# A change to a kernel

A Trainium2 kernel in raw Bass. Each change is traced through the code before it is run; then its result is given, and at the end why.

## The inputs

From the reference program:

~~~python
D_MODEL = 1024
BATCH = 1
SEQ = 128
DEPTH = 1
DEC_BATCH = 1
DEC_SEQ = 2048
PAST_LEN = 128
GRID_W = 64
D_MIX = D_MODEL
D_RNN = D_MIX // 2
D_HY = D_MIX - D_RNN
N_RNN_HEADS = 8
RNN_HEAD_DIM = D_RNN // N_RNN_HEADS
RG_CONV_W = 4
RG_C = 8.0
HY_CONV_W = 3
HY_ORDER = 2
HY_BANDS = 16
HY_EMB = 1 + 2 * HY_BANDS
HY_FH = 64
HY_DECAY_TARGET = 1e-2
HY_DECAY_PCT_SHORT = 0.3
HY_DECAY_PCT_LONG = 1.5
D_FF = ((8 * D_MODEL // 3 + 127) // 128) * 128
FFN_CONV_W = 3
D_IN = 2 * D_RNN + 3 * D_HY
N_MOD = 6
EPS = 1e-6
kernel_name = 'hymba_rglru_hyena_prefix_dit_step'
~~~

The reference program's inputs, by name, type and shape:

~~~text
x_prompt: float32 [1, 128, 1024]
x_sample: float32 [1, 2048, 1024]
state_rglru: float32 [1, 1, 2, 512]
c: float32 [1, 1024]
c_ctx: float32 [1024]
w_ada: float32 [1, 1024, 6144]
b_ada: float32 [1, 6144]
g_norm1: float32 [1, 1024]
g_norm2: float32 [1, 1024]
w_in: float32 [1, 1024, 2560]
rg_conv_w: float32 [1, 4, 512]
rg_conv_b: float32 [1, 512]
rg_gate_w: float32 [1, 2, 2, 8, 64, 64]
rg_gate_b: float32 [1, 2, 2, 512]
rg_a: float32 [1, 2, 512]
hy_conv_w: float32 [1, 3, 1536]
hy_conv_b: float32 [1, 1536]
hf_w1: float32 [1, 33, 64]
hf_b1: float32 [1, 64]
hf_w2: float32 [1, 64, 64]
hf_b2: float32 [1, 64]
hf_w3: float32 [1, 64, 2048]
hf_freq: float32 [1, 2, 64]
hy_bias: float32 [1, 2, 512]
g_rnn_out: float32 [1, 512]
g_hy_out: float32 [1, 512]
w_out: float32 [1, 1024, 1024]
w_up: float32 [1, 1024, 5632]
ffn_conv_w: float32 [1, 3, 3, 2816]
ffn_conv_b: float32 [1, 2816]
w_down: float32 [1, 2816, 1024]
g_final: float32 [1024]
~~~

## The kernel

This version passes the check below. Parts that the changes do not touch are left out, as marked.

~~~python
import math
from contextlib import ExitStack
import numpy as np
import concourse.bass as bass
from concourse import mybir
from concourse.alu_op_type import AluOpType as ALU
F32 = mybir.dt.float32
F32R = mybir.dt.float32r
ACT = mybir.ActivationFunctionType
P = 128
D_MODEL = 1024
KM = D_MODEL // P
# ... lines 13 to 17 left out
CT = D_RNN // P
D_FF = 2816
KF = D_FF // P
HY_BANDS = 16
HY_EMB = 1 + 2 * HY_BANDS
HY_FH = 64
# ... lines 24 to 28 left out
TILE_BLOCKS = [(0, 4), (4, 4), (8, 4), (12, 3), (15, 2)]
TOKEN_BLOCKS = [(first * P, count * P) for first, count in TILE_BLOCKS]
NB = len(TOKEN_BLOCKS)
CTX_AT = SEQ_LAT
TT = T // P
POS_LAT, POS_CTX = 2 * SEQ_LAT, 2 * SEQ_CTX
POS = POS_LAT + POS_CTX
POS_HALF = POS // 2
# ... lines 37 to 46 left out
LAT, CTX = 0, 1
# ... lines 48 to 52 left out
UNITS = ([(kind, n) for ct in range(CT) for kind, n in (("x", ct), ("y", ct), ("h", 2 * ct), ("h", 2 * ct + 1))]
         + [("h", n) for n in range(2 * CT, 3 * CT)])
PAD_AT_LAT, PAD_AT_CTX = 2, 2 + SEQ_LAT + 3
# ... lines 56 to 69 left out
def weight_buffers(sb, sem, zero, tag):
    return {
# ... lines 72 to 77 left out
        "ready": sem(f"{tag}_w_ready"),
        "block_done": sem(f"{tag}_block_done"),
    }
def weight_split(nc, pool, wb, n, u, first=False, free=None):
# ... lines 82 to 86 left out
    nc.gpsimd.tensor_tensor(wb["lo"][:, u], wb["whole"][:], wb["hi"][:, u].bitcast(F32),
                            ALU.subtract).then_inc(wb["ready"], 1)
ADA_CHUNKS, MLP_SLOTS = ADA_EARLY // 512, 4
HOME_AFTER = 4 * CT + 2
LAST_PARTS = [(2, [(0, 1000, 0)]), (4, [(1000, 1880, 1000)]),
# ... lines 92 to 98 left out
def in_proj(nc, sem, d, keep):
    with ExitStack() as ctx:
        def sb(name, shape, dt=F32):
            return ctx.enter_context(nc.sbuf_tensor(name, shape, dt))
# ... lines 103 to 113 left out
        work = sb("softplus_work", [P, 6, 2 * CT])
# ... lines 115 to 170 left out
        squared, mean_ready, root_ready, rstd_ready, row_scaled, turned, value_ready, hi_ready, lo_ready = (
# ... lines 172 to 193 left out
        with nc.Block() as block:
            @block.sync
            def _(sp):
# ... lines 197 to 206 left out
                def load_row(t):
                    if t >= 8:
                        before = next(b for b, (first, count) in enumerate(TILE_BLOCKS) if t - 8 < first + count)
                        sp.wait_ge(turned, KM * before + KM)
# ... lines 211 to 216 left out
                for half in range(2):
                    at = half * HY_FH
                    to, of = slice(at, at + HY_FH), slice(half * POS_HALF, half * POS_HALF + POS_HALF)
                    sp.dma_start(w1[at:at + HY_EMB, to], d["mlp_w1"]).then_inc(mlp_loaded, 16)
                    sp.dma_start(w2[to, to], d["mlp_w2"]).then_inc(mlp_loaded, 16)
# ... lines 222 to 229 left out
                sp.wait_ge(wb["ready"], 1)
# ... lines 231 to 243 left out
                for n in range(N_IN):
# ... lines 245 to 251 left out
                    if n + 2 < N_IN:
                        sp.wait_ge(wb["ready"], n + 2)
# ... lines 254 to 256 left out
                    if n == HOME_AFTER:
# ... lines 258 to 261 left out
                        for way in range(2):
                            half = slice(way * HY_FH, way * HY_FH + HY_FH)
                            to, of = by_position(keep["hidden"][half]), by_position(d["hidden"])
                            sp.dma_start(to[:, 0:32, half], of[:, 0:32, half]).then_inc(home_loaded, 16)
                            sp.dma_start(to[:, 32 + way], of[:, 32 + way]).then_inc(home_loaded, 16)
# ... lines 267 to 273 left out
                early = LAST_PARTS[-2][1][0][1]
                sp.dma_start(d["pre"][pre_slot(*UNITS[N_IN - 1])][:, :early], result[:, :early]).then_inc(parts_stored, 16)
                sp.wait_ge(result_ready, stores_before(N_IN))
                sp.dma_start(d["pre"][pre_slot(*UNITS[N_IN - 1])][:, early:], result[:, early:]).then_inc(result_stored, 16)
# ... lines 278 to 283 left out
            def _(act):
                def evict(n):
                    kind, _ = UNITS[n]
                    if kind == "y":
                        if stores_before(n):
                            act.wait_ge(result_stored, 16 * stores_before(n))
                        for b, (s, w) in enumerate(TOKEN_BLOCKS):
                            act.wait_ge(wb["block_done"], n * NB + b + 1)
                            nc.scalar.activation(result[:, s:s + w], banks[:, b, :w],
                                                 ACT.Gelu_apprx_tanh).then_inc(bank_free, 1)
                        act.wait_ge(bank_free, n * NB + NB)
                        act.sem_inc(result_ready, 1)
                        return
                    if stores_before(n):
                        act.wait_ge(result_ready, stores_before(n))
                    if x_before(n):
                        act.wait_ge(x_ready, x_before(n))
                    for b, (s, w) in enumerate(TOKEN_BLOCKS):
                        act.wait_ge(wb["block_done"], n * NB + b + 1)
                        for at, width, m in segments(s, w):
                            to = at + (PAD_AT_LAT if m == LAT else PAD_AT_CTX - CTX_AT)
                            last = nc.scalar.activation(padded[:, to:to + width], banks[:, b, at - s:at - s + width],
                                                        ACT.Copy)
                        last.then_inc(bank_free, 1)
                def gates(ct, direction):
# ... lines 309 to 314 left out
                    for gate in range(2):
                        at = gb0 + (2 * direction + gate) * CT + ct
                        for b, (s, w) in enumerate(TOKEN_BLOCKS):
                            n = gate_number(ct, direction, gate, b)
                            act.wait_ge(gate_mm, n + 1)
                            if gate == 0:
                                to = root[:, s:s + w]
                            elif direction == 0:
                                to = gated_x[:, s:s + w]
                            else:
                                to = gate_i[:, b % 2, :w]
# ... lines 326 to 377 left out
                def evict_first(i):
# ... lines 379 to 385 left out
                    for at, width, m in segments(s, w):
                        to = at + (PAD_AT_LAT if m == LAT else PAD_AT_CTX - CTX_AT)
# ... lines 388 to 393 left out
                nc.scalar.activation(work[:, 1, :], work[:, 0, :], ACT.Exp).then_inc(act_done, 1)
# ... lines 395 to 431 left out
                act.wait_ge(lo_ready, KM * NB)
# ... lines 433 to 442 left out
            def _(dve):
                own = Steps(dve, tap_done)
                def convolve_last(n):
                    kind, tile = UNITS[n]
# ... lines 447 to 468 left out
                def convolve(n):
                    kind, tile = UNITS[n]
# ... lines 471 to 477 left out
                    for tap in range(first_tap, 4):
# ... lines 479 to 495 left out
                        else:
                            last.then_inc(x_ready if kind == "x" else result_ready, 1)
# ... lines 498 to 555 left out
                def build_pick():
                    for group in range(4):
                        at = ident[:, COND_COLS * group:COND_COLS * group + 2]
                        if group:
                            dve.wait_ge(pick_ready, group)
# ... lines 561 to 584 left out
                def mean(b):
# ... lines 586 to 588 left out
                    nc.vector.tensor_scalar(at, at, 1.0 / D_MODEL, EPS, ALU.mult, ALU.add).then_inc(mean_ready, 1)
# ... lines 590 to 597 left out
                def value(b, k):
# ... lines 599 to 602 left out
                    if n >= 4:
                        dve.wait_ge(lo_ready, n - 3)
# ... lines 605 to 610 left out
                def low(b, k):
                    n = KM * b + k
                    dve.wait_ge(hi_ready, n + 1)
                    nc.vector.tensor_tensor(in_block(xl_first, xl_rest, b, k), by_tile(values(n), b),
                                            in_block(xh_first, xh_rest, b, k).bitcast(F32),
                                            ALU.subtract).then_inc(lo_ready, 1)
# ... lines 617 to 664 left out
            def _(pool):
# ... lines 666 to 696 left out
                pool.wait_ge(wb["ready"], N_IN)
                for n, part in enumerate((upper[:, :33, :HY_FH], upper[:, 32, HY_FH:], lower[:, :32, HY_FH:], lower[:, 33])):
                    nc.gpsimd.memset(part, 0.0).then_inc(filled, 1)
                    pool.wait_ge(filled, FILLED["act_c"] + n + 1)
            @block.tensor
            def _(pe):
                def chunk(c):
# ... lines 704 to 706 left out
                    for k in range(KM):
                        group = k % 4
# ... lines 709 to 749 left out
                def first_product(i, k):
                    u, b = FIRST_UNITS[i]
                    if k == 0:
                        pe.wait_ge(wb["ready"], u + 1)
# ... lines 754 to 759 left out
                    pe.wait_ge(lo_ready, KM * b + k + 1)
                    product(banks[:, i % NB], b, u, [k])
                def unit(n):
                    pe.wait_ge(wb["ready"], n + 1)
# ... lines 764 to 835 left out
CONV_CHAIN = CONV_FIRST + CONV_MIDDLE + CONV_LAST
FILTER_CHAIN = FILTER_FIRST + FILTER_SECOND
# ... lines 838 to 861 left out
def eighths(t, j, apart):
    order = "p (h a b) -> p h a b" if apart else "p (a h b) -> p h a b"
    return t[:, :SEQ_LAT].rearrange(order, h=2, b=32)[:, :, :, 8 * j:8 * j + 8]
def hyena(nc, sem, d, keep, finished):
    with ExitStack() as ctx:
        def sb(name, shape, dt=F32):
            return ctx.enter_context(nc.sbuf_tensor(name, shape, dt))
# ... lines 869 to 909 left out
        def each_turn(engine, batch, both=True):
# ... lines 911 to 916 left out
            for turn in range(2 * CT):
                ct, order = divmod(turn, 2)
                for stage, j in (FIRST_TURN if turn == 0 else BOTH if turn < 2 * CT - 1 else SEND_FIRST + ONLY_CONV):
                    batch(stage, j, ct, order, turn, turn + 1)
        def sends_before(stage, j, turn, f_turn):
            return (f_turn if stage == "f_first" else turn) * 2 + j // 4
        with nc.Block() as block:
            @block.sync
            def _(sp):
# ... lines 926 to 930 left out
                def load_gates(ct, order):
                    sp.dma_start(gates[:], d["pre"][ct + (1 + order) * CT]).then_inc(gates_loaded, 16)
# ... lines 933 to 937 left out
                def batch(stage, j, ct, order, turn, f_turn):
# ... lines 939 to 953 left out
                    elif stage == "bulk_first" and turn:
                        wait_for_turn(turn - 1)
                        if order == 0:
                            store_z(ct - 1)
                        load_gates(ct, order)
                    elif stage == "bulk_last" and ct + 1 < CT:
                        if order == 1:
# ... lines 961 to 974 left out
            def _(pe):
                def batch(stage, j, ct, order, turn, f_turn):
                    if (stage, j) in CONV_CHAIN:
                        at = CONV_CHAIN.index((stage, j))
                        bank = conv_bank[:, at % 4, :]
                        if at >= 4:
                            before, jb = CONV_CHAIN[at - 4]
                            pe.wait_ge(biased if before == "back2" else out[before], turn * BATCHES[before] + jb + 1)
                        elif turn:
                            pe.wait_ge(biased, turn * 4 - 3 + at)
                    elif (stage, j) in FILTER_CHAIN:
                        at = FILTER_CHAIN.index((stage, j))
                        bank = filter_bank[:, at % 3]
                        before, jb = FILTER_CHAIN[at - 3 if at >= 3 else 21 + at]
                        if at >= 3:
                            pe.wait_ge(out[before], f_turn * 8 + (jb + 1))
                            if before == "f_second":
                                pe.wait_ge(re_ready, f_turn * 9 + (jb + 2))
                        elif turn is not None:
                            pe.wait_ge(out[before], f_turn * 8 + (jb - 7))
                            if before == "f_second":
                                pe.wait_ge(re_ready, f_turn * 9 + (jb - 7))
                    four = lambda t: t.rearrange("p (q c) -> p q c", q=4)
                    if stage == "turn_rows":
                        if order == 0:
# ... lines 1000 to 1002 left out
                        for q in range(4):
                            last = pe.transpose(four(bank)[:, q], (v, z)[order][:, 4 * j + q:SEQ_LAT:16], ident[:])
# ... lines 1005 to 1036 left out
                    elif stage == "taps":
                        if j == 0 and f_ct(order, turn, ct):
                            pe.wait_ge(w3_loaded, f_ct(order, turn, ct) * 16)
                        for q in range(4):
                            rt = 4 * j + q
                            last = pe.matmul(four(bank)[:, q], hidden[:, rt * P:rt * P + P],
                                             w3[:, f_order(order, turn)], start=True, stop=True)
# ... lines 1044 to 1055 left out
                    elif stage == "ctx_turn":
                        if order == 0:
# ... lines 1058 to 1061 left out
                        last = pe.transpose(ctx_bank[:, 0, :P], (v, z)[order][:, CTX_AT:T], ident[:])
                    elif stage == "ctx_forward":
                        pe.wait_ge(out["ctx_turn"], turn + 1)
                        pe.wait_ge(out["ctx_taps"], taps_done(turn))
                        for part in range(2):
                            last = pe.matmul(ctx_bank[:, 0, P * part:P * part + P], ctx_fwd[:, 0, part], ctx_rows[:],
                                             start=True, stop=True)
                    elif stage == "ctx_back":
# ... lines 1070 to 1072 left out
                        for part in range(2):
                            last = pe.matmul(ctx_bank[:, 1, :P], ctx_y[:, part], ctx_inv[:, part],
                                             start=(part == 0), stop=(part == 1))
                    elif stage == "ctx_taps":
                        if turn is not None:
                            pe.wait_ge(out["ctx_turn"], turn + 1)
                        for half in range(2):
                            last = pe.matmul(ctx_bank[:, 1, P * half:P * half + P],
                                             hidden[:, POS_LAT + half * P:POS_LAT + half * P + P],
                                             w3[:, f_order(order, turn)], start=True, stop=True)
                    elif stage == "ctx_filter":
# ... lines 1084 to 1088 left out
                        for part in range(2):
                            for half in range(2):
                                last = pe.matmul(ctx_bank[:, 0, P * part:P * part + P], ctx_fwd[:, half, part],
                                                 ctx_taps[:, half], start=(half == 0), stop=(half == 1))
                    elif stage == "ada":
# ... lines 1094 to 1098 left out
                        for k in range(KM):
                            group = k % 4
                            q = slice(COND_COLS * group, COND_COLS * group + COND_COLS)
# ... lines 1102 to 1111 left out
            def _(act):
                def batch(stage, j, ct, order, turn, f_turn):
# ... lines 1114 to 1140 left out
                    elif stage == "second":
# ... lines 1142 to 1146 left out
                        to = swapped[:, j % 2].rearrange("p q c -> p (q c)")
                        nc.scalar.activation(to[0:64], bank[64:128], ACT.Copy)
                        nc.scalar.activation(to[64:128], bank[0:64], ACT.Copy).then_inc(swap_ready, 1)
# ... lines 1150 to 1153 left out
                    elif stage == "f_second":
                        act.wait_ge(mm[stage], f_turn * 8 + j + 1)
                        to = f_re[:, 4 * j:4 * j + 4].rearrange("p q c -> p (q c)")
                        nc.scalar.activation(to[0:64], filtered[0:64], ACT.Copy)
                        last = nc.scalar.activation(to[64:128], filtered[0:64], ACT.Copy).then_inc(re_ready, 1)
# ... lines 1159 to 1187 left out
            def _(pool):
# ... lines 1189 to 1191 left out
                def batch(stage, j, ct, order, turn, f_turn):
# ... lines 1193 to 1198 left out
                    elif stage == "back2":
# ... lines 1200 to 1204 left out
                        nc.gpsimd.tensor_tensor(eighths(z, j, order == 0),
# ... lines 1206 to 1209 left out
            def _(dve):
                def batch(stage, j, ct, order, turn, f_turn):
# ... lines 1212 to 1214 left out
                    bias = params[:, bass.ds(ct + (hb0 + order * CT), 1)]
# ... lines 1216 to 1226 left out
                    elif stage == "back2":
# ... lines 1228 to 1230 left out
                        nc.vector.scalar_tensor_tensor(
                            out=gated[:, j % 2].rearrange("p (m b) -> p m b", b=8),
                            in0=(v, z)[order][:, :SEQ_LAT].rearrange("p (m b) -> p m b", b=32)[:, :, 8 * j:8 * j + 8], scalar=bias,
                            in1=bank.rearrange("p (b m) -> p m b", b=8), op0=ALU.mult, op1=ALU.add).then_inc(biased, 1)
                    elif stage == "taps":
                        if j == 0 and f_ct(order, turn, ct):
                            dve.wait_ge(decay_loaded, f_ct(order, turn, ct) * 16)
# ... lines 1238 to 1242 left out
                    elif stage == "f_second":
# ... lines 1244 to 1246 left out
                        to = flat4(f_im[:, 4 * j:4 * j + 4])
                        nc.vector.tensor_copy(to[64:128], filtered[64:128])
                        last = nc.vector.tensor_scalar(to[0:64], filtered[64:128], -1.0, None, ALU.mult)
# ... lines 1250 to 1262 left out
                    elif stage == "ctx_forward":
                        dve.wait_ge(mm[stage], turn + 1)
                        u_re, u_im = ctx_bank[:, 0, 0:P], ctx_bank[:, 0, P:2 * P]
                        for part, (p, q, op) in enumerate(((0, 1, ALU.subtract), (1, 2, ALU.add))):
                            done = turn * 4 + 2 * part
                            nc.vector.tensor_tensor(ctx_y[:, part], u_re, ctx_f[:, p], ALU.mult)
                            nc.vector.tensor_tensor(ctx_tmp[:, part], u_im, ctx_f[:, q], ALU.mult).then_inc(ctx_step, 1)
                            dve.wait_ge(ctx_step, done + 1)
                            last = nc.vector.tensor_tensor(ctx_y[:, part], ctx_y[:, part], ctx_tmp[:, part], op)
# ... lines 1272 to 1274 left out
                    elif stage == "ctx_back":
                        dve.wait_ge(mm[stage], turn + 1)
                        dve.wait_ge(gates_loaded, turn * 16 + 16)
                        nc.vector.scalar_tensor_tensor(out=ctx_tmp[:, 0], in0=(v, z)[order][:, CTX_AT:], scalar=bias,
# ... lines 1279 to 1299 left out
def f_order(order, turn):
    return 0 if turn is None else 1 - order
def f_ct(order, turn, ct):
    return 0 if turn is None else ct + order
# ... lines 1304 to 1306 left out
UP_BLOCKS = [(0, 4), (4, 4), (8, 4), (12, 3), (15, 2)]
def spread_columns(pe, bank, column, ident, tiles):
    for n in range(tiles):
        last = pe.matmul(bank[:, n * P:n * P + P], column(n).broadcast_to([P, P]), ident[:], start=True, stop=True)
    return last
DOWN_ORDER = [TT - 1] + list(range(TT - 1))
# ... lines 1313 to 1327 stand in the diff
        m["h"] = sb("down_h", [P, 3, DOWN_WIDE])
        m["hh"], m["hl"] = sb("down_h_hi", [P, 2, DOWN_WIDE], F32R), sb("down_h_lo", [P, 2, DOWN_WIDE], F32R)
        m["gated"] = sb("down_gated", [P, 512])
# ... lines 1331 to 1346 stand in the diff
    column, gate, gain, h, hh, hl, gated = (memory[q] for q in ("column", "gate", "gain", "h", "hh", "hl", "gated"))
    banks = up["banks"]
    w_loaded = [sem(f"down_w_loaded{slot}") for slot in range(3)]
    h_loaded = [sem(f"down_h_loaded{slot}") for slot in range(3)]
    x_loaded = [sem(f"down_x_loaded{slot}") for slot in range(4)]
    stored = [sem(f"y_stored{slot}") for slot in range(4)]
    w_hi, w_ready, h_hi, h_ready, k_done, tile_done, half_done, sum_ready = (sem("down_" + q) for q in (
        "w_hi", "w_ready", "h_hi", "h_ready", "k_done", "tile_done", "half_done", "sum_ready"))
    gate_loaded, gain_loaded, gate_done, added, squared, mean_ready, root_ready, rstd_ready, result_ready = (
        sem("down_" + q) for q in ("gate_loaded", "gain_loaded", "gate_done", "added", "squared", "mean_ready",
                                   "root_ready", "rstd_ready", "result_ready"))
    steps = [(g, k) for g in range(len(DOWN_GROUPS)) for k in range(KF)]
    work = [down_work(g) for g in range(len(DOWN_GROUPS))]
    LAST = TT - 1
    def x(slot):
# ... lines 1362 to 1369 stand in the diff
        first, count = DOWN_ORDER[DOWN_GROUPS[g][0]], len(DOWN_GROUPS[g])
        if g == 0:
            return [(0, (TT - 1) * P, P), (P, 0, 2 * P)]
        return [(0, first * P, count * P)]
    def width(g):
        return len(DOWN_GROUPS[g]) * P
    def h_count(slot, n):
        return 16 * sum(len(tokens(steps[i][0])) for i in range(slot, n + 1, 3))
    def wait_for_step(engine, n):
        g, k = steps[n]
        if k == KF - 1:
            engine.wait_ge(tile_done, DOWN_GROUPS[g][-1] + 1)
        else:
            engine.wait_ge(k_done, n + 1 - g)
# ... lines 1384 to 1400 stand in the diff
            sp.dma_start(x(i % 4), d["x1"][DOWN_ORDER[i]]).then_inc(x_loaded[i % 4], 16)
        def load_gate(m):
            sp.dma_start(gate[:], d["gate_rows"][m].unsqueeze(0).broadcast_to([P, D_MODEL])).then_inc(gate_loaded, 16)
# ... lines 1404 to 1418 stand in the diff
        sp.wait_ge(up["gate_rows_stored"], 32)
# ... lines 1420 to 1435 stand in the diff
            if k in work[g]["store"]:
                store(work[g]["store"][k])
            if k in work[g]["load"]:
                load_x(work[g]["load"][k])
        for half in range(2):
            cols = slice(512 * half, 512 * half + 512)
# ... lines 1442 to 1445 left out
    def tensor(pe):
        def tile(n, at):
            g, k = steps[n]
            i = DOWN_GROUPS[g][at]
            if k == 0:
                if i == 0:
                    pe.wait_ge(up["gate_out"], KF * NB + 2)
                elif i < 4:
                    pe.wait_ge(up["factor_free"], (KF - 1) * NB + 2 * i - 1)
                else:
                    pe.wait_ge(gate_done, 2 * (i - 4) + 2)
                if i >= 6 and i % 3 == 0:
                    pe.wait_ge(squared, i - 3)
            for half in range(2):
                cols = slice(512 * half, 512 * half + 512)
                for j, (v, part) in enumerate(((hh, 0), (hh, 1), (hl, 0))):
                    last = pe.matmul(bank(i, half), v[:, n % 2, at * P:at * P + P], weights(k, part)[:, cols],
                                     start=(k == 0 and j == 0), stop=(k == KF - 1 and j == 2))
                if i == LAST and k == KF - 1 and half == 0:
                    last.then_inc(half_done, 1)
            if k == KF - 1:
                last.then_inc(tile_done, 1)
            elif at == len(DOWN_GROUPS[g]) - 1:
                last.then_inc(k_done, 1)
# ... lines 1470 to 1489 stand in the diff
            act.wait_ge(up["block_done"], 2 * KF * NB)
        if k == W_LAST:
            act.wait_ge(up["h_stored"], 16 * (KF + 1))
        nc.scalar.activation(weights(k, 0), x(k % 3), ACT.Copy).then_inc(w_hi, 1)
    def h_high(act, n):
        g = steps[n][0]
        act.wait_ge(h_loaded[n % 3], h_count(n % 3, n))
        if n >= 2:
            wait_for_step(act, n - 2)
        nc.scalar.activation(hh[:, n % 2, :width(g)], h[:, n % 3, :width(g)], ACT.Copy).then_inc(h_hi, 1)
    def scalar(act):
        def square(i):
            act.wait_ge(added, 2 * (3 * (i // 3) + 3) if i < DOWN_GROUPS[-2][0] else 2 * i + 2)
            if i:
                act.wait_ge(result_ready, i)
            nc.scalar.activation(spare(i), x(i % 4), ACT.Square, accum_out=column[:, 0:1]).then_inc(squared, 1)
        def root(i):
            act.wait_ge(mean_ready, i + 1)
            nc.scalar.activation(column[:, 0:1], column[:, 0:1], ACT.Sqrt).then_inc(root_ready, 1)
        for k in range(2, KF):
            split_w(act, k)
            h_high(act, k)
        for n in range(KF, len(steps)):
            g, k = steps[n]
            h_high(act, n)
            if k in work[g]["square"]:
                square(work[g]["square"][k])
            if k in work[g]["root"]:
                root(work[g]["root"][k])
        for half in range(2):
# ... lines 1520 to 1523 left out
            nc.scalar.activation(bank(LAST + 1, half), x(LAST % 4)[:, cols], ACT.Square,
                                 accum_out=column[:, half:half + 1]).then_inc(squared, 1)
        root(LAST)
    def low_part(engine, ready, n):
        w = width(steps[n][0])
        ready.wait_ge(h_hi, n + 1)
        engine.tensor_tensor(hl[:, n % 2, :w], h[:, n % 3, :w], hh[:, n % 2, :w].bitcast(F32),
                             ALU.subtract).then_inc(h_ready, 1)
    def gpsimd_early(pool):
        for k in range(2):
            pool.wait_ge(w_hi, k + 1)
            nc.gpsimd.tensor_tensor(weights(k, 1), x(k % 3), weights(k, 0).bitcast(F32), ALU.subtract).then_inc(w_ready, 1)
            low_part(nc.gpsimd, pool, k)
    def vector(dve):
        def split_w(k):
            dve.wait_ge(w_hi, k + 1)
            if k == 2:
                dve.wait_ge(w_ready, k)
            nc.vector.tensor_tensor(weights(k, 1), x(k % 3), weights(k, 0).bitcast(F32), ALU.subtract).then_inc(w_ready, 1)
        def evict(i):
            if i < LAST:
                dve.wait_ge(tile_done, i + 1)
            if i < 2:
                dve.wait_ge(gate_loaded, 16 * (i + 1))
            dve.wait_ge(x_loaded[i % 4], 16 * (i // 4 + 1))
            for half in range(2):
                cols = slice(512 * half, 512 * half + 512)
                if i or half:
                    dve.wait_ge(added, 2 * i + half)
                if i == LAST:
                    dve.wait_ge((half_done, tile_done)[half], (1, i + 1)[half])
                nc.vector.tensor_tensor(gated[:], bank(i, half), gate[:, cols], ALU.mult).then_inc(gate_done, 1)
                dve.wait_ge(gate_done, 2 * i + half + 1)
                nc.vector.tensor_tensor(x(i % 4)[:, cols], x(i % 4)[:, cols], gated[:], ALU.add).then_inc(added, 1)
        def mean(i):
            dve.wait_ge(squared, i + 1)
            nc.vector.tensor_scalar(column[:, 0:1], column[:, 0:1], 1.0 / D_MODEL, EPS, ALU.mult, ALU.add)\
              .then_inc(mean_ready, 1)
        def reciprocal(i):
            dve.wait_ge(root_ready, i + 1)
            nc.vector.reciprocal(column[:, 0:1], column[:, 0:1]).then_inc(rstd_ready, 1)
            dve.wait_ge(rstd_ready, i + 1)
        def scale(i):
            reciprocal(i)
            if i == 0:
                dve.wait_ge(gain_loaded, 16)
            nc.vector.scalar_tensor_tensor(out=x(i % 4), in0=x(i % 4), scalar=column[:, 0:1], in1=gain[:],
                                           op0=ALU.mult, op1=ALU.mult).then_inc(result_ready, 1)
        for k in range(2, KF):
            split_w(k)
            if k == 2:
                dve.wait_ge(h_ready, k)
            low_part(nc.vector, dve, k)
        for n in range(KF, len(steps)):
            g, k = steps[n]
            low_part(nc.vector, dve, n)
            if k in work[g]["evict"]:
                evict(work[g]["evict"][k])
            if k in work[g]["mean"]:
                mean(work[g]["mean"][k])
            if k in work[g]["scale"]:
                scale(work[g]["scale"][k])
        evict(LAST)
        dve.wait_ge(squared, LAST + 2)
        nc.vector.tensor_tensor(column[:, 0:1], column[:, 0:1], column[:, 1:2], ALU.add).then_inc(sum_ready, 1)
        dve.wait_ge(sum_ready, 1)
        mean(LAST)
        reciprocal(LAST)
        for half in range(2):
# ... lines 1593 to 1599 stand in the diff
    memory = down_memory(nc)
    with ExitStack() as ctx:
        def sb(name, shape, dt=F32):
            return ctx.enter_context(nc.sbuf_tensor(name, shape, dt))
        row = D_MODEL
        xh_first, xl_first = (sb(q + "_first", [P, DIRECT, KM, P], F32R) for q in ("xh2", "xl2"))
# ... lines 1606 to 1612 left out
        wb = weight_buffers(sb, sem, keep["zero"], "up")
# ... lines 1614 to 1640 left out
        x_stored = [sem(f"x1_stored{u}") for u in range(3)]
# ... lines 1642 to 1646 left out
        hi_ready, lo_ready = sem("up_x_hi_ready"), sem("up_x_lo_ready")
        gate_rows_stored = sem("gate_rows_stored")
        line_filled, grid_filled, tap_done = sem("line_filled"), sem("grid_filled"), sem("up_tap_done")
        gate_out, factor_free, conv_ready, gelu_ready, h_ready, h_stored = (
            sem("up_" + q) for q in ("gate_out", "factor_free", "conv_ready", "gelu_ready", "h_ready", "h_stored"))
# ... lines 1652 to 1673 left out
        down = ffn_down(nc, down_sem, d, keep, memory, {
            "banks": banks, "h": h[:], "lo_ready": lo_ready, "x_stored": x_stored, "h_ready": h_ready, "h_stored": h_stored,
            "block_done": wb["block_done"], "gate_out": gate_out, "factor_free": factor_free,
            "gate_rows_stored": gate_rows_stored})
        with nc.Block() as block:
            @block.sync
            def _(sp):
                def load_w(k):
                    if k >= 2:
                        sp.wait_ge(out_w_ready, k - 1)
                    sp.dma_start(w_whole[:, k % 2], d["w_out"][k]).then_inc(out_w_loaded[k % 2], 16)
# ... lines 1685 to 1690 left out
                def load_x(t):
                    if t >= 3:
                        sp.wait_ge(x_scaled, t - 2)
                        sp.wait_ge(x_stored[t % 3], 16 * (t // 3))
                    sp.dma_start(x[:, t % 3], d["x_rows"][t]).then_inc(x_loaded[t % 3], 16)
                def store_x(t):
                    sp.wait_ge(added, t + 1)
                    sp.dma_start(d["x1"][t], x[:, t % 3]).then_inc(x_stored[t % 3], 16)
# ... lines 1699 to 1706 left out
                def load_xn(t):
                    n = t - DIRECT
                    if n >= 4:
                        sp.wait_ge(hi_ready, t - 3)
                        sp.wait_ge(lo_ready, t - 3)
                    elif n % 2:
                        s = 14 + n // 2
                        sp.wait_ge(x_scaled, s + 1)
                        sp.wait_ge(x_stored[s % 3], 16 * (s // 3 + 1))
# ... lines 1716 to 1719 left out
                load_w(0)
                load_o(0)
                load_w(1)
                load_o(1)
                for k in range(2, KM):
                    load_w(k)
                    if k < 5:
                        load_x(k - 2)
                for t in range(TT + 1):
# ... lines 1729 to 1742 left out
                                         mod[:, GATE2:GATE2 + KM, m],
                                         allow_slow_non_contiguous=True).then_inc(gate_rows_stored, 16)
                    if t == 8:
                        sp.dma_start(wb["whole"][:], d["w_up"][0]).then_inc(wb["loaded"], 16)
                    if t == 11:
                        sp.wait_ge(wb["ready"], 1)
# ... lines 1749 to 1760 stand in the diff
                def split_w(k):
                    act.wait_ge(out_w_loaded[k % 2], 16 * (k // 2 + 1))
                    nc.scalar.activation(w_hi[:, k], w_whole[:, k % 2], ACT.Copy,
                                         scale=params[:, go0 + k:go0 + k + 1]).then_inc(out_w_hi, 1)
                def split_o(t):
                    if t < TT:
# ... lines 1767 to 1796 left out
                def lower(t):
# ... lines 1798 to 1801 left out
                    elif t >= 4:
                        act.wait_ge(lo_ready, t - 3)
# ... lines 1804 to 1817 left out
                def tile(f, early=None):
                    for b in range(NB):
                        act.wait_ge(wb["block_done"], block_count(f, GATE, b))
                        start = UP_BLOCKS[b][0] * P
                        for at, width, m in block_parts(b):
                            bank = factor_bank[:, 1] if isinstance(f, int) and f == b == 0 else gate_bank[:, b % 2]
                            source = bank[:, at - start:at - start + width]
                            if m == LAT:
                                y = at // GRID_W + 1
                                last = nc.scalar.activation(grid[:, y:y + width // GRID_W, 1:1 + GRID_W],
                                                            source.rearrange("p (y x) -> p y x", x=GRID_W), ACT.Copy)
# ... lines 1829 to 1836 stand in the diff
                split_o(0)
                for k in range(1, KM):
                    split_w(k)
                    if k == 3:
                        root_o(0)
                act.wait_ge(gate_spread, 2)
# ... lines 1843 to 1867 left out
                with act.Fori(1, KF - 1) as f:
                    tile(f)
                tile(KF - 1, down["scalar_early"])
                down["scalar"](act)
            @block.gpsimd
            def _(pool):
# ... lines 1874 to 1901 left out
                with pool.Fori(2, KF) as pair:
                    for u in range(2):
                        weight_split(nc, pool, wb, pair * 2 + u, u)
                down["gpsimd_early"](pool)
            @block.tensor
            def _(pe):
# ... lines 1908 to 1924 left out
                def accumulate(t, which_half, n):
                    a = 4 * t + 2 * which_half + n
                    if a >= 5:
                        before, i = divmod(a - 5, 4)
                        if i < 2:
                            pe.wait_ge(r_out, 2 * before + i + 1)
                        else:
                            pe.wait_ge(h_out, 2 * before + i - 1)
# ... lines 1933 to 1935 left out
                    for k in range(4 * which_half, 4 * which_half + 4):
                        if t == 0:
                            pe.wait_ge(out_w_ready, k + 1)
                        for j, (left, right) in enumerate(((oh, w_hi), (oh, w_lo), (ol, w_hi))):
# ... lines 1940 to 1942 left out
                def product(out, b, u):
# ... lines 1944 to 1946 left out
                    for k in range(KM):
                        for j, (weight, value, rest) in enumerate(parts):
# ... lines 1949 to 1972 left out
                pe.wait_ge(wb["ready"], 2)
                for unit, b in FIRST_BLOCKS:
                    pe.wait_ge(lo_ready, sum(UP_BLOCKS[b]))
# ... lines 1976 to 1990 left out
                with pe.Fori(1, KF) as f:
                    pe.wait_ge(wb["ready"], f * 2 + 1)
                    gates(f, 0)
                    pe.wait_ge(wb["ready"], f * 2 + 2)
# ... lines 1995 to 1997 left out
                down["tensor"](pe)
            @block.vector
            def _(dve):
                def split_w(k):
                    dve.wait_ge(out_w_hi, k + 1)
                    nc.vector.scalar_tensor_tensor(out=w_lo[:, k], in0=w_whole[:, k % 2],
                                                   scalar=params[:, go0 + k:go0 + k + 1], in1=w_hi[:, k].bitcast(F32),
                                                   op0=ALU.mult, op1=ALU.subtract).then_inc(out_w_ready, 1)
                def mean_o(t):
                    if t < TT:
                        at = columns_o[:, t % 2]
                        dve.wait_ge(o_summed, t + 1)
                        nc.vector.tensor_scalar(at, sums, 2.0 / D_MODEL, EPS, ALU.mult, ALU.add).then_inc(o_mean, 1)
# ... lines 2011 to 2015 left out
                def rstd_x(t):
                    dve.wait_ge(x_squared, t + 1)
                    nc.vector.tensor_scalar(columns_x[:], columns_x[:], 1.0 / D_MODEL, EPS, ALU.mult, ALU.add)\
# ... lines 2019 to 2046 left out
                def low(t):
                    dve.wait_ge(hi_ready, t + 1)
                    nc.vector.tensor_tensor(in_tile(xl_first, xl_rest, t), normed(t),
                                            in_tile(xh_first, xh_rest, t).bitcast(F32),
                                            ALU.subtract).then_inc(lo_ready, 1)
# ... lines 2052 to 2054 left out
                for k in range(KM):
                    split_w(k)
# ... lines 2057 to 2079 left out
                dve.sem_inc(h_stored, 16)
                def tile(f):
                    own = Steps(dve, tap_done, f * (len(taps) - 1))
                    dve.wait_ge(gate_out, f * NB + (2 + NB))
                    dve.wait_ge(h_stored, f * 16 + 16)
                    for n, (dy, dx) in enumerate(taps):
                        weight = params[:, bass.ds(f + (fw0 + n * KF), 1)]
                        y = h[:, :SEQ_LAT].rearrange("p (y x) -> p y x", x=GRID_W)
                        window = grid[:, dy:dy + GRID_H, dx:dx + GRID_W]
                        if n == 0:
                            last = nc.vector.tensor_scalar(y, window, weight, params[:, bass.ds(f + fb0, 1)],
                                                           ALU.mult, ALU.add)
                        else:
                            last = nc.vector.scalar_tensor_tensor(out=y, in0=window, scalar=weight, in1=y,
                                                                  op0=ALU.mult, op1=ALU.add)
                        if dy == 1:
                            y, window = h[:, CTX_AT:], line[:, dx:dx + SEQ_CTX]
                            if dx == 0:
                                last = nc.vector.tensor_scalar(y, window, weight, params[:, bass.ds(f + fb0, 1)],
                                                               ALU.mult, ALU.add)
                            else:
                                last = nc.vector.scalar_tensor_tensor(out=y, in0=window, scalar=weight, in1=y,
                                                                      op0=ALU.mult, op1=ALU.add)
                        if n < len(taps) - 1:
                            own.done(last)
                            own.wait()
                        else:
                            last.then_inc(conv_ready, 1)
                    dve.wait_ge(gelu_ready, f + 1)
                    for b in reversed(range(NB)):
                        s, w = UP_BLOCKS[b][0] * P, UP_BLOCKS[b][1] * P
                        dve.wait_ge(wb["block_done"], block_count(f, FACTOR, b))
                        nc.vector.tensor_tensor(h[:, s:s + w], h[:, s:s + w], factor_bank[:, b, :w],
                                                ALU.mult).then_inc(factor_free, 1)
                    dve.wait_ge(factor_free, f * NB + NB)
                    dve.sem_inc(h_ready, 1)
                tile(0)
                with dve.Fori(1, KF) as f:
                    tile(f)
                down["vector"](dve)
# ... lines 2120 to 2128 left out
    first, filter_first = np.zeros((2, 32, 2, 32, 2, 2)), np.zeros((64, 2, 32, 2, 2))
# ... lines 2130 to 2192 left out
def build(nc, d):
    with ExitStack() as ctx:
# ... lines 2195 to 2200 left out
        keep = {name: ctx.enter_context(nc.sbuf_tensor(name, shape, F32)) for name, shape in (
# ... lines 2202 to 2205 left out
        keep["filled"] = ctx.enter_context(nc.semaphore("filled"))
        home_life = ExitStack()
        for name, shape in (("home", [P, 2 * POS]), ("w3", [P, 2, P]), ("f_first_t", [P, P])):
            keep[name] = home_life.enter_context(nc.sbuf_tensor(name, shape, F32))
# ... lines 2210 to 2227 left out
def units(w, order=None):
    k, n = w.shape
    u = w.reshape(k // P, P, n // P, P).transpose(2, 1, 0, 3)
    return np.ascontiguousarray(u if order is None else u[order])
def layout(x_prompt, x_sample, state_rglru, c, c_ctx, w_ada, b_ada, g_norm1, g_norm2, w_in, rg_conv_w, rg_conv_b,
           rg_gate_w, rg_gate_b, rg_a, hy_conv_w, hy_conv_b, hf_w1, hf_b1, hf_w2, hf_b2, hf_w3, hf_freq, hy_bias,
           g_rnn_out, g_hy_out, w_out, w_up, ffn_conv_w, ffn_conv_b, w_down, g_final):
    f32 = np.float32
    first_column = {"x": 0, "y": CT, "h": 2 * CT}
    order_in = [first_column[kind] + n for kind, n in UNITS]
# ... lines 2238 to 2248 left out
    first, filter_first, second, back1, back2 = latent_tables()
    ctx_forward, ctx_back = context_tables()
    feats, decay = filter_tables()
    up = units(w_up[0])
# ... lines 2253 to 2288 left out
~~~

## The check

Each version is built for the chip and then run in the instruction-level simulator with its race detector on. The run must end, and the outputs must be finite and agree with the reference within bounds. A version can fail by a data race, a semaphore race, a deadlock, NaN or inf, wrong values, a read of memory that it has not written, or a refusal by the build. The simulator fills memory that was never written with NaN and refuses most reads of bytes that still belong to an earlier tile.

## Change 1, to the kernel above

~~~diff
--- before.py
+++ after.py
@@ -1313,15 +1313,16 @@
 DOWN_GROUPS = [range(s, s + 3) for s in range(0, TT - 2, 3)] + [range(TT - 2, TT - 1), range(TT - 1, TT)]
 DOWN_WIDE = 3 * P
 W_EARLY, W_LAST = 2, KF - 6
+EARLY_HIDDEN = 3
 def down_memory(nc):
     with ExitStack() as ctx:
         def sb(name, shape, dt=F32):
             return ctx.enter_context(nc.sbuf_tensor(name, shape, dt))
-        m = {"w_last": sb("down_w_last", [P, KF - W_LAST, 2, D_MODEL], F32R), "column": sb("down_column", [P, 2])}
+        m = {"w_last": sb("down_w_last", [P, 2, KF - W_LAST, D_MODEL], F32R), "column": sb("down_column", [P, 2])}
         sb("down_gap", [P, 462])
         m["x_three"] = sb("down_x", [P, 3, D_MODEL])
-        m["w_early"] = sb("down_w_early", [P, W_EARLY, 2, D_MODEL], F32R)
-        m["w_mid"] = sb("down_w", [P, W_LAST - W_EARLY, 2, D_MODEL], F32R)
+        m["w_early"] = sb("down_w_early", [P, 2, W_EARLY, D_MODEL], F32R)
+        m["w_mid"] = sb("down_w", [P, 2, W_LAST - W_EARLY, D_MODEL], F32R)
         m["gate"], m["gain"] = sb("down_gate", [P, D_MODEL]), sb("down_gain", [P, D_MODEL])
         m["x_fourth"] = sb("down_x_fourth", [P, D_MODEL])
         sb("down_gap_high", [P, 16])
@@ -1331,16 +1332,18 @@
     return m
 def down_work(g):
     kinds = ("evict", "square", "mean", "root", "scale", "store", "load")
+    first = {KF - 1: DOWN_GROUPS[g][0]} if len(DOWN_GROUPS[g]) == 3 else {}
     if g == 0:
-        return {kind: {} for kind in kinds}
+        return {kind: first if kind == "evict" else {} for kind in kinds}
     before = DOWN_GROUPS[g - 1]
     if len(DOWN_GROUPS[g]) == 3:
-        at = ((0, 1, 2), (3, 4, 5), (3, 4, 5), (3, 4, 5), (3, 4, 5), (6, 8, 10), (11, 13, 15))
+        at = ((0, 1), (3, 4, 5), (3, 4, 5), (3, 4, 5), (3, 4, 5), (6, 8, 10), (11, 13, 15))
     elif len(before) == 3:
-        at = ((0, 3, 6), (8, 12, 16), (9, 13, 17), (10, 14, 18), (11, 15, 19), (14, 18, 21), (19,))
+        at = ((0, 3), (8, 12, 16), (9, 13, 17), (10, 14, 18), (11, 15, 19), (14, 18, 21), (19,))
     else:
         at = ((1,), (3,), (4,), (5,), (6,), (9,), ())
     work = {kind: dict(zip(steps, before)) for kind, steps in zip(kinds, at)}
+    work["evict"] = dict(zip(at[0], before[-len(at[0]):])) | first
     work["load"] = {k: before[0] + 4 + n for n, k in enumerate(at[-1]) if before[0] + 4 + n < TT}
     return work
 def ffn_down(nc, sem, d, keep, memory, up):
@@ -1362,8 +1365,8 @@
         return memory["x_three"][:, slot] if slot < 3 else memory["x_fourth"][:]
     def weights(k, part):
         if k < W_EARLY:
-            return memory["w_early"][:, k, part]
-        return memory["w_mid"][:, k - W_EARLY, part] if k < W_LAST else memory["w_last"][:, k - W_LAST, part]
+            return memory["w_early"][:, part, k]
+        return memory["w_mid"][:, part, k - W_EARLY] if k < W_LAST else memory["w_last"][:, part, k - W_LAST]
     def bank(i, half):
         return banks[:, 2 * (3 - i % 4) + half]
     def tokens(g):
@@ -1384,17 +1387,25 @@
     def spare(i):
         pair = 3 - (3 * (i // 3) + 2) % 4
         return banks.rearrange("p (s n) c -> p s (n c)", n=2)[:, pair]
+    def load_h(sp, n):
+        g, k = steps[n]
+        if n >= 3:
+            sp.wait_ge(h_ready, n - 2)
+        for to, at, w in tokens(g):
+            sp.dma_start(h[:, n % 3, to:to + w], d["hidden_ff"][k][:, at:at + w]).then_inc(h_loaded[n % 3], 16)
+    def load_w(sp, k):
+        if k >= 3:
+            sp.wait_ge(w_ready, k - 2)
+        sp.dma_start(x(k % 3), d["w_down"][k]).then_inc(w_loaded[k % 3], 16)
+    def sync_early(sp):
+        sp.wait_ge(up["lo_ready"], TT)
+        for u in range(3):
+            sp.wait_ge(up["x_stored"][u], 16 * len(range(u, TT, 3)))
+        sp.wait_ge(up["h_stored"], 16 * (EARLY_HIDDEN + 1))
+        for k in range(3):
+            load_w(sp, k)
+            load_h(sp, k)
     def sync(sp):
-        def load_h(n):
-            g, k = steps[n]
-            if n >= 3:
-                sp.wait_ge(h_ready, n - 2)
-            for to, at, w in tokens(g):
-                sp.dma_start(h[:, n % 3, to:to + w], d["hidden_ff"][k][:, at:at + w]).then_inc(h_loaded[n % 3], 16)
-        def load_w(k):
-            if k >= 3:
-                sp.wait_ge(w_ready, k - 2)
-            sp.dma_start(x(k % 3), d["w_down"][k]).then_inc(w_loaded[k % 3], 16)
         def load_x(i):
             if i >= 4:
                 sp.wait_ge(stored[i % 4], 16 * (i // 4))
@@ -1404,15 +1415,9 @@
         def store(i):
             sp.wait_ge(result_ready, i + 1)
             sp.dma_start(d["y"][DOWN_ORDER[i]], x(i % 4)).then_inc(stored[i % 4], 16)
-        sp.wait_ge(up["lo_ready"], TT)
-        for u in range(3):
-            sp.wait_ge(up["x_stored"][u], 16 * len(range(u, TT, 3)))
-        for k in range(3):
-            load_w(k)
-            load_h(k)
         for k in range(3, 5):
-            load_w(k)
-            load_h(k)
+            load_w(sp, k)
+            load_h(sp, k)
         sp.wait_ge(up["h_ready"], KF)
         sp.dma_start(d["hidden_ff"][KF - 1], up["h"]).then_inc(up["h_stored"], 16)
         sp.wait_ge(up["block_done"], 2 * KF * NB)
@@ -1420,16 +1425,16 @@
         load_gate(CTX)
         sp.dma_start(gain[:], d["g_final"].unsqueeze(0).broadcast_to([P, D_MODEL])).then_inc(gain_loaded, 16)
         for k in range(5, KF):
-            load_w(k)
+            load_w(sp, k)
             if k == KF - 1:
                 sp.wait_ge(up["h_stored"], 16 * (KF + 1))
-            load_h(k)
+            load_h(sp, k)
         sp.wait_ge(w_ready, KF)
         for i in range(4):
             load_x(i)
         for n in range(KF, len(steps)):
             g, k = steps[n]
-            load_h(n)
+            load_h(sp, n)
             if (g, k) == (1, 1):
                 sp.wait_ge(gate_done, 2)
                 load_gate(LAT)
@@ -1470,20 +1475,19 @@
         def ready(n):
             pe.wait_ge(w_ready, steps[n][1] + 1)
             pe.wait_ge(h_ready, n + 1)
-        for n in range(2):
-            ready(n)
-            tile(n, 0)
-        for n in range(2):
-            for at in range(1, 3):
-                tile(n, at)
-        for n in range(2, len(steps)):
-            ready(n)
-            for at in range(len(DOWN_GROUPS[steps[n][0]])):
-                tile(n, at)
-    def scalar_early(act):
-        for k in range(2):
-            split_w(act, k)
-            h_high(act, k)
+        for g, group in enumerate(DOWN_GROUPS):
+            order = [(k, at) for k in range(KF) for at in range(len(group))]
+            if g == 0:
+                order[:6] = [(0, 0), (1, 0), (0, 1), (0, 2), (1, 1), (1, 2)]
+            if len(group) == 3:
+                order[-6:] = [(KF - 2, 0), (KF - 1, 0), (KF - 2, 1), (KF - 2, 2), (KF - 1, 1), (KF - 1, 2)]
+            for k, at in order:
+                if at == 0:
+                    ready(g * KF + k)
+                tile(g * KF + k, at)
+    def scalar_early(act, k):
+        split_w(act, k)
+        h_high(act, k)
     def split_w(act, k):
         act.wait_ge(w_loaded[k % 3], 16 * (k // 3 + 1))
         if k == W_EARLY:
@@ -1593,7 +1597,7 @@
             cols = slice(512 * half, 512 * half + 512)
             nc.vector.scalar_tensor_tensor(out=x(LAST % 4)[:, cols], in0=x(LAST % 4)[:, cols], scalar=column[:, 0:1],
                                            in1=gain[:, cols], op0=ALU.mult, op1=ALU.mult).then_inc(result_ready, 1)
-    return {"sync": sync, "tensor": tensor, "scalar_early": scalar_early, "scalar": scalar,
+    return {"sync_early": sync_early, "sync": sync, "tensor": tensor, "scalar_early": scalar_early, "scalar": scalar,
             "gpsimd_early": gpsimd_early, "vector": vector}
 def out_and_up(nc, sem, d, keep, finished, down_sem):
     pitch = GRID_W + 2
@@ -1749,12 +1753,17 @@
                         sp.dma_start(wb["whole"][:], d["w_up"][1]).then_inc(wb["loaded"], 16)
                 for t in range(DIRECT + 4, KEPT):
                     load_xn(t)
-                with sp.Fori(1, KF) as f:
+                def tile(f):
                     for u in range(2):
                         sp.wait_ge(wb["ready"], f * 2 + u)
                         sp.dma_start(wb["whole"][:], d["w_up"][f * 2 + u]).then_inc(wb["loaded"], 16)
                     sp.wait_ge(h_ready, f)
                     sp.dma_start(d["hidden_ff"][f - 1], h[:]).then_inc(h_stored, 16)
+                with sp.Fori(1, EARLY_HIDDEN + 1) as f:
+                    tile(f)
+                down["sync_early"](sp)
+                with sp.Fori(EARLY_HIDDEN + 1, KF) as f:
+                    tile(f)
                 down["sync"](sp)
             @block.scalar
             def _(act):
@@ -1829,8 +1838,8 @@
                             else:
                                 last = nc.scalar.activation(line[:, 1:1 + SEQ_CTX], source, ACT.Copy)
                         last.then_inc(gate_out, 1)
-                    if early:
-                        early(act)
+                        if early and b < W_EARLY:
+                            early(act, b)
                     act.wait_ge(conv_ready, f + 1)
                     nc.scalar.activation(h[:], h[:], ACT.Gelu_apprx_tanh).then_inc(gelu_ready, 1)
                 split_w(0)
~~~

### Trace

1. The diff, in order.
 - `down_memory`: `w_last`, `w_early` and `w_mid` swap their k and part axes; `EARLY_HIDDEN = 3` is new.
 - `down_work`: the evict of a three-tile group's first tile moves to step `KF - 1` of its own group, group 0 included. The following group evicts the remaining two at (0, 1) or (0, 3).
 - `weights`: indices follow the new axes.
 - sync: `load_h` and `load_w` are hoisted; `sync_early` gets the loads k = 0..2, with a new wait on `h_stored`.
 - tensor: each three-tile group's last six (k, at) pairs are reordered.
 - `scalar_early(act, k)` runs one k per call.
 - returned dict: adds `sync_early`.
 - up-phase sync loop: split at `EARLY_HIDDEN + 1`, with `sync_early` between the halves.
 - up-phase scalar tile: `early` is called after gate blocks b = 0 and 1 instead of after all of them.

2. Weight layout. `w_early` holds 2·2·1024 floats per partition both before and after. `w_mid` holds 14·2·1024 and `w_last` 6·2·1024, so later addresses do not move. `weights(1, 0)` becomes `w_early[:, 0, 1]` and `weights(0, 1)` becomes `w_early[:, 1, 0]`; these two 1024-float chunks trade places. All writers and readers go through `weights`, so each (k, part) has one disjoint place. The first writes into mid and last still stand behind `block_done` at k = 2 and `h_stored` at k = 16. Indices stay in bounds: k = 21 gives 21 − 16 = 5 of 6. This closes.

3. Are hidden rows 0, 1 and 2 in DRAM when `sync_early` reads them? `dve.sem_inc(h_stored, 16)` gives 16. The stores at f = 1, 2, 3 write `hidden_ff[0..2]` and bring it to 64. The wait is 16·(3 + 1) = 64, so all three have landed. Rows 3 and 4 are read after the second loop. At f = 21, `wait_ge(h_ready, 21)` implies vector tile 20 passed `h_stored` ≥ 336, which covers rows 0..19. Row 20 is covered by `h_ready` ≥ 22, and row 21 by its own wait on 16·23.

4. Does the split loop drop or repeat a trip? First half f = 1..3, second half f = 4..21: the same 21 trips. `load_w` and `load_h` for k < 3 wait for nothing from the down phase, so `sync_early` cannot block the up loop on down work. Its waits on `lo_ready` = 17 and on `x_stored` concern the earlier preparation stage, which the up loop does not feed. What `down_x` and `down_h` overlap is decided partly by omitted allocations, but the old loads already ran while the last gate and factor products were live.

5. `early` at b = 0 and 1. `scalar_early(act, 0)` waits for `w_loaded[0]` ≥ 16 and `h_loaded[0]` ≥ `h_count(0, 0)` = 16·2 = 32, since `tokens(0)` has two pieces. Both come from `sync_early`. `w_hi` and `h_hi` reach 1, then 2 as before. Whether `w_early` shares bytes with the weights PE still uses for gate blocks 2..4 rests on omitted allocations, so this stays open as a small risk.

6. PE order. In group 0 the tail is (20,0), (21,0), (20,1), (20,2), (21,1), (21,2). Can PE demand step 21 before something only `k_done` of step 20 allows? `h_high(21)` waits for step 19, meaning `k_done` ≥ 20, already posted. `load_h(21)` needs `h_ready` ≥ 19 and `load_w(21)` needs `w_ready` ≥ 19, also available. `h_high(22)` overwrites `hh` slot 0 only after `k_done` ≥ 21, posted at (20, 2), after (20, 0). Each tile's k order stays ascending and `start` and `stop` still fall on its own first and last product. `tile_done` counts 1, 2, 3 in tile order. This part holds.

7. The evict tables, run by hand.
 - Group 0: `first = {21: 0}`, so `work[0]["evict"] = {21: 0}`.
 - Group 1: `before` is 0, 1, 2 and `at[0]` is (0, 1), so the table is {0: 1, 1: 2} with {21: 3} added.
 - Group 2: {0: 4, 1: 5, 21: 6}.
 
 Tile 0 therefore has its only evict entry in group 0 at k = 21.

8. Who reads `work[0]["evict"]`? In `vector`, steps of group 0 go through `for k in range(2, KF):`, whose body is `split_w(k)`, the k = 2 wait and `low_part(nc.vector, dve, k)`. It does not consult `work`. The table is consulted only under `for n in range(KF, len(steps)):`, whose first n is 22, meaning (g, k) = (1, 0). No hunk changes either loop, and the only other call is `evict(LAST)`. The whole `vector` body up to the final half loop is printed, so `evict(0)` is never emitted.

9. Consequence at n = 22. After `low_part`, the vector queue calls `evict(1)`. It waits `tile_done` ≥ 2, which PE can supply. Next, `if i < 2: dve.wait_ge(gate_loaded, 16 * (i + 1))` asks for 32. Sync has issued `load_gate(CTX)` for 16; the second, `load_gate(LAT)` at (1, 1), stands behind `sp.wait_ge(gate_done, 2)`. `gate_done` is incremented only inside `evict`, so it is 0. Vector waits for sync's load and sync waits for vector's product.

10. Is there another way past? Even with the gate loaded, `evict(1)` at half 0 waits `added` ≥ 2, and `added` is incremented only in `evict`: it would be 0. Scalar's `square(0)` at (1, 3) waits `added` ≥ 6 as well, and PE's tile 4 waits `gate_done` ≥ 2. Nothing else releases these counters, whatever the schedule.

11. Weighing. The hang is certain on every schedule and needs no unseen line. The only competing possibility is a race from the earlier `w_early` writes, which the printed lines do not establish. The expected result is a stop with vector waiting on `gate_loaded` ≥ 32 and sync on `gate_done` ≥ 2.

Verdict before the run: it deadlocks (chance of passing: 3 in 100).

### Result

The version deadlocked.

~~~text
DeadlockException: Deadlock detected!
simulate(): machine quiescent with 29 timeline(s) still parked — deadlock:
  core 0 I-11813: parked on SemWait { wait: SyncWait { sync_type: semaphore, id: 111, ant_name: Some("down_gate_done"), wait_mode: sem_ge_imm, wait_value: Some(2), wait_reg: None }, receive_overhead_ns: 0 }
  core 0 I-12833: parked on SemWait { wait: SyncWait { sync_type: semaphore, id: 132, ant_name: Some("down_h_loaded0"), wait_mode: sem_ge_imm, wait_value: Some(272), wait_reg: None }, receive_overhead_ns: 4 }
  core 0 I-15802: parked on SemWait { wait: SyncWait { sync_type: semaphore, id: 111, ant_name: Some("down_gate_done"), wait_mode: sem_ge_imm, wait_value: Some(2), wait_reg: None }, receive_overhead_ns: 29 }
  core 0 I-18667: parked on SemWait { wait: SyncWait { sync_type: semaphore, id: 113, ant_name: Some("down_gate_loaded"), wait_mode: sem_ge_imm, wait_value: Some(32), wait_reg: None }, receive_overhead_ns: 11 }
  core 0 I-
~~~

## Trying a fix

Step 8 found it: group 0's vector loop never consults `work`. Both `down_gate_done` waits of 2 are sync's and PE's tile 4's; `down_gate_loaded` 32 is `evict(1)`; `down_h_loaded0` 272 is scalar's step 24, whose load sync has not reached. The last entry is cut.

~~~diff
--- before.py
+++ after.py
@@ -1579,4 +1579,6 @@
                 dve.wait_ge(h_ready, k)
             low_part(nc.vector, dve, k)
+            if k in work[0]["evict"]:
+                evict(work[0]["evict"][k])
         for n in range(KF, len(steps)):
             g, k = steps[n]
~~~

At k = 21 both operands of the last step are already produced, so PE can finish tile 0. The first gate and `load_x(0)` need only `w_ready` 22 and earlier counts. `evict(0)` then raises `gate_done` and `added` to 2, which frees sync, PE and `evict(1)`. Later groups already read their table. The hazards left are the early `w_early` writes over omitted allocations and a race in the newly reached tail; the run passed the early writes without a report. Chance of passing: 88 in 100.

The patched version passed the check.

The run confirms that issuing `evict(0)` from group 0's own table at k = 21 lets the program end with correct values; the patched version was not run on a chip. The patch cures the fault: the missing product is now issued, and no wait is loosened. It gives up no part of the change. Vector's other loop over steps, from `KF` on, already reads the evict table, so no second place needs mending.

## Why change 1 failed

A wait whose needed increment stands behind that same wait, or is never issued, cannot be met; this follows from the code's own counters. Before the change, group 1's table held tile 0 at k = 0, in the loop that does read `work`, so its evict came before tile 1's and asked only for the first gate. The Trainium skill's page on debugging hangs names unsatisfiable semaphore waits as a cause of hangs, so a chip would hang too; not run.

The trace in hindsight. The trace's forecast was right. Step 8 decided it, by checking which loop consults `work`; step 9 then named the pair of waits that the message shows. The recounts in steps 7 and 10 hold.

Steps 4 and 5 left buffer overlap resting on omitted allocations. The patched version keeps the early loads and the early `w_early` writes, and the simulator reported no race in it; that settles the doubt for the checker, not for a chip.

To carry over. When a change moves work into a schedule table under a different group or step, check that the loop covering that step actually reads the table. Then trace every wait fed by the moved call's increments.
